# A change to a kernel

A Trainium2 kernel in raw Bass. Each change is traced through the code before it is run; then its result is given, and at the end why.

## The inputs

From the reference program:

~~~python
D_MODEL = 1024
BATCH = 1
SEQ = 1024
DEPTH = 2
DEC_BATCH = 8
DEC_SEQ = 4
PAST_LEN = 512
PAGE_SIZE = 128
N_EVEN = (DEPTH + 1) // 2
N_ODD = DEPTH // 2
RET_H = 4
RET_DK = 128
RET_DV = 128
RET_CHUNK = 128
ROPE_BASE = 10000.0
ATT_H = 4
ATT_DH = 128
ATT_BLOCK = 128
IDX_H = 8
IDX_DIM = 64
TOPK_MAX = 256
REL_BUCKETS = 32
REL_MAX_DIST = 128
POOL_WINDOWS = (2, 4, 8, 16)
POOL_GROUPS = 4
POOL_DIM = D_MODEL // 2
POOL_GC = POOL_DIM // POOL_GROUPS
POOL_PAST = 15
D_INNER = D_MODEL // 2
SSM_P = 64
SSM_H = D_INNER // SSM_P
SSM_G = 2
SSM_N = 128
CONV_W = 4
CONV_DIM = D_INNER + 2 * SSM_G * SSM_N
SSD_CHUNK = 128
FF_DIM = -(-8 * D_MODEL // (3 * 256)) * 256
EPS = 1e-6
EVEN_SPLITS = (RET_H * RET_DK, RET_H * RET_DK, RET_H * RET_DV, RET_H * RET_DV,
               ATT_H * ATT_DH, ATT_H * ATT_DH, ATT_H * ATT_DH, IDX_H * IDX_DIM, IDX_DIM, IDX_H)
EVEN_PROJ = sum(EVEN_SPLITS)
ODD_SPLITS = (POOL_DIM, D_INNER, CONV_DIM, SSM_H)
ODD_PROJ = sum(ODD_SPLITS)
~~~

The reference program's inputs, by name, type and shape:

~~~text
x_prompt: float32 [1, 1024, 1024]
x_sample: float32 [8, 4, 1024]
cache_k: float32 [1, 40, 128, 4, 128]
cache_v: float32 [1, 40, 128, 4, 128]
cache_kidx: float32 [1, 40, 128, 64]
state_ret: float32 [1, 8, 4, 128, 128]
state_pool: float32 [1, 8, 15, 512]
state_conv: float32 [1, 8, 3, 1024]
state_ssm: float32 [1, 8, 8, 64, 128]
page_table: int32 [8, 4]
norm_mix: float32 [2, 1024]
norm_ffn: float32 [2, 1024]
w_in_even: float32 [1, 1024, 4168]
w_out_even: float32 [1, 1024, 1024]
q_norm: float32 [1, 128]
k_norm: float32 [1, 128]
rel_bias: float32 [32, 4]
w_in_odd: float32 [1, 1024, 2056]
w_out_odd: float32 [1, 1024, 1024]
pool_w: float32 [1, 4, 128, 128]
pool_scale: float32 [1, 512]
conv_w: float32 [1, 4, 1024]
conv_b: float32 [1, 1024]
dt_bias: float32 [1, 8]
a_log: float32 [1, 8]
d_skip: float32 [1, 8]
ssm_norm: float32 [1, 512]
w_gate: float32 [2, 1024, 2816]
w_up: float32 [2, 1024, 2816]
w_down: float32 [2, 2816, 1024]
~~~

## The kernel

This version passes the check below. Parts that the changes do not touch are left out, as marked.

~~~python
import math
from contextlib import ExitStack
import numpy as np
import concourse.bass as bass
from concourse import mybir
F32 = mybir.dt.float32
F32R = mybir.dt.float32r
I32 = mybir.dt.int32
U32 = mybir.dt.uint32
ALU = mybir.AluOpType
ACT = mybir.ActivationFunctionType
AX = mybir.AxisListType
P = 128
D = 1024
KD = D // P
SEQ = 1024
NB, NT = 8, 4
NS = NB * NT
T = SEQ + NS
# ... lines 20 to 32 left out
PW = 512
# ... lines 34 to 36 left out
CW = 4
CD = 1024
# ... lines 39 to 119 left out
def build_program(nc, ins, outs, const_dram, place, kept):
    with ExitStack() as whole:
        g = Room()
        g.nc = nc
        g.ins, g.outs = ins, outs
# ... lines 125 to 128 left out
        g.sem = new_semaphore
        g.slot_sems = lambda name, n: [new_semaphore(f"{name}{i}") for i in range(n)]
        g.ps = whole.enter_context(nc.psum_tensor("ps", [P, 8, 512], F32))
# ... lines 132 to 135 left out
        def scratch(name, shape):
            return nc.dram_tensor(name, shape, F32).ap()
# ... lines 138 to 141 left out
        def room(stack, name, shape, dt=F32, side=None):
            return stack.enter_context(nc.sbuf_tensor(name, shape, dt, side=side))
        g.room = room
# ... lines 145 to 190 left out
def stage_load(g):
# ... lines 192 to 194 left out
    with ExitStack() as st:
        ring = g.room(st, "x_rows", [P, 3, D])
        block = st.enter_context(nc.Block())
        @block.sync
        def _(sp):
            sp.dma_start(g.cst[:, :], g.const_dram[:, 0:g.kept]).then_inc(consts_in, 16)
            for t in range(TILES):
                if t >= 3:
                    sp.wait_ge(rows_turned, 2 * (t - 2))
                src = g.ins["x_prompt"][0, t * P:(t + 1) * P, :] if t < SMP else \
                    g.ins["x_sample"].rearrange("b t d -> (b t) d")
                sp.dma_start(ring[0:rows(t), t % 3, :], src).then_inc(rows_in[t % 3], 16)
        @block.gpsimd
        def _(pool):
            for n, (w, l) in enumerate((("norm_mix", 0), ("norm_mix", 1), ("norm_ffn", 0), ("norm_ffn", 1))):
                with nc.allow_non_contiguous_dma("a vector of 1024 across the partitions"):
                    pool.dma_start(g.gain[:, n, :], g.ins[w][l].rearrange("(k p) -> p k", p=P)).then_inc(gains_in, 16)
            pool.wait_ge(gains_in, 64)
# ... lines 213 to 227 left out
        def _(dve):
            for n in range(2 * TILES):
                t, half = n // 2, n % 2
                dve.wait_ge(rows_turned, n + 1)
                dve.tensor_copy(g.xt[:, 4 * half:4 * half + 4, t * P:t * P + rows(t)],
                                g.ps[:, n % 4, :].rearrange("p (k i) -> p k i", k=4)[:, :, 0:rows(t)]
                                ).then_inc(rows_placed, 1)
# ... lines 235 to 239 left out
        n_scalar, n_tensor, n_vector, _ = split_norm(g, which, tag, sq, total[:, :])
        block = st.enter_context(g.nc.Block())
        @block.sync
        def _(sp):
            if spill:
                for k in range(KD):
                    sp.dma_start(g.xt_spill[:, k, :], g.xt[:, k, :]).then_inc(spilled, 16)
                sp.wait_ge(spilled, 16 * KD)
        @block.scalar
        def _(act):
            n_scalar(act)
        @block.tensor
        def _(pe):
            n_tensor(pe)
        @block.vector
        def _(dve):
            n_vector(dve)
def stage_index(g):
    nc = g.nc
    w_in, w_rounded, w_split = g.slot_sems("ix_weights", 2), g.sem("ix_rounded"), g.sem("ix_split")
# ... lines 260 to 262 left out
    projected, copied = g.sem("ix_projected"), g.sem("ix_copied")
    stored = g.sem("ix_stored")
    scored, rectified, weighted = g.sem("ix_scored"), g.sem("ix_rectified"), g.sem("ix_weighted")
    pages_turned, pages_placed = g.sem("ix_turned"), g.sem("ix_placed")
    chain = g.sem("ix_chain")
# ... lines 268 to 272 left out
    with ExitStack() as st:
# ... lines 274 to 293 left out
        block = st.enter_context(nc.Block())
# ... lines 295 to 318 left out
        def _(pool):
            pool.memset(qz[:, :, :, :, :], 0.0).then_inc(placed_rows, 1)
            pool.wait_ge(table_in, 16)
            pool.tensor_scalar(ids[:, :], table[:, :], float(PAGE), g.c("page_row"), ALU.mult, ALU.add
                               ).then_inc(placed_rows, 1)
            pool.wait_ge(placed_rows, 2)
            for n in range(NB * NPAGE):
                for c in range(2):
                    pool.indirect_dma_start(out=pages[:, n, c, :], out_offset=None, in_=key_rows,
                                            in_offset=bass.IndirectOffsetOnAxis(ap=ids[:, n:n + 1], axis=0)
                                            ).then_inc(w_pages, 16)
# ... lines 330 to 428 left out
        def _(dve):
            done = [0]
            def link(op):
                done[0] += 1
                op.then_inc(chain, 1)
                dve.wait_ge(chain, done[0])
# ... lines 435 to 503 left out
def stage_project_even(g):
    nc = g.nc
    projected, copied = g.sem("pe_projected"), g.sem("pe_copied")
    w_in, w_rounded, w_split = g.sem("pe_weights"), g.sem("pe_rounded"), g.sem("pe_split")
    stored = g.slot_sems("pe_stored", 4)
    found, replaced = g.sem("pe_found"), g.sem("pe_replaced")
    with ExitStack() as st:
# ... lines 511 to 515 left out
        block = st.enter_context(nc.Block())
# ... lines 517 to 566 left out
        def _(pool):
            for n in range(EVEN_TM * KD):
                m, k = n // KD, n % KD
                pool.wait_ge(w_rounded, n + 1)
                pool.tensor_tensor(wl[:, m % 2, k, :], w[:, k, :], wh[:, m % 2, k, :].bitcast(F32), ALU.subtract
                                   ).then_inc(w_split, 1)
        @block.vector
        def _(dve):
            done = [0, 0]
# ... lines 576 to 591 left out
def stage_retention(g):
# ... lines 593 to 598 left out
    turned, copied, scored, masked, made, state = (g.sem(f"rt_{n}") for n in
                                                   ("turned", "copied", "scored", "masked", "made", "state"))
    s_turned, s_copied, s_laid, s_scored, s_masked, s_made, s_out, s_kv, s_kv_read = (
        g.sem(f"rt_s_{n}") for n in ("turned", "copied", "laid", "scored", "masked", "made", "out", "kv", "kv_read"))
    gated, mixed, placed, state_out, chain = (g.sem(f"rt_{n}") for n in
                                              ("gated", "mixed", "placed", "state_out", "chain"))
    rms_ready, root_ready = g.sem("rt_rms"), g.sem("rt_root")
    with ExitStack() as st:
# ... lines 607 to 624 left out
        block = st.enter_context(nc.Block())
        ident = g.c("ident")
# ... lines 627 to 629 left out
        def src(m):
            return g.proj[m, 0:SEQ, :].rearrange("(c p) n -> p c n", p=P)
        def rotate(engine, which, link):
            buf, decay, done = ((q, "ret_q", q_rotated), (k, "ret_k", k_rotated))[which]
# ... lines 634 to 636 left out
            def group(n):
# ... lines 638 to 641 left out
                first, second = part[:, :, :, 0, :], part[:, :, :, 1, :]
# ... lines 643 to 675 left out
        def _(pool):
            done = [0]
            def link(op):
                done[0] += 1
                op.then_inc(k_chain, 1)
                pool.wait_ge(k_chain, done[0])
# ... lines 682 to 799 left out
        def _(dve):
            done = [0]
            def link(op):
                done[0] += 1
                op.then_inc(chain, 1)
                dve.wait_ge(chain, done[0])
# ... lines 806 to 853 left out
def stage_attention_prep(g):
    nc = g.nc
    zeroed, q_in, k_in, v_in, small_in = (g.sem(f"ap_{n}") for n in ("zeroed", "q_in", "k_in", "v_in", "small_in"))
    rms, root, chain = g.sem("ap_rms"), g.sem("ap_root"), g.sem("ap_chain")
    normed_q, normed_k, stored = g.sem("ap_normed_q"), g.sem("ap_normed_k"), g.sem("ap_stored")
    turned, placed = g.sem("ap_turned"), g.sem("ap_placed")
    bias_made, bias_read, bias_out, hank_in = (g.sem(f"ap_bias_{n}") for n in ("made", "read", "out", "in"))
    with ExitStack() as st:
# ... lines 862 to 868 left out
        block = st.enter_context(nc.Block())
# ... lines 870 to 896 left out
        def _(pool):
            for buf in (q, k, g.va):
                pool.memset(buf[:, SMP, :], 0.0).then_inc(zeroed, 1)
# ... lines 900 to 915 left out
        def _(act):
            act.wait_ge(bias_made, 1)
            act.copy(row[:, :], g.ps[0:H, 7, 0:384]).then_inc(bias_read, 1)
            for n in range(2):
                act.wait_ge(rms, n + 1)
                act.activation(ms[:, n, :], ms[:, n, :], ACT.Sqrt).then_inc(root, 1)
            for n, (which, t) in enumerate(jobs):
                act.wait_ge(turned, n + 1)
                act.copy((g.qt, g.kt)[which][:, :, t * P:t * P + rows(t)],
                         g.ps[:, n % 4, :].rearrange("p (h i) -> p h i", h=H)[:, :, 0:rows(t)]).then_inc(placed, 1)
        @block.vector
        def _(dve):
            done = [0]
            def link(op):
                done[0] += 1
                op.then_inc(chain, 1)
                dve.wait_ge(chain, done[0])
# ... lines 933 to 936 left out
            for n, (buf, arrived, normed) in enumerate(((k, k_in, normed_k), (q, q_in, normed_q))):
# ... lines 938 to 941 left out
                dve.tensor_scalar(ms[:, n, :], ms[:, n, :], 1.0 / P, EPS, ALU.mult, ALU.add).then_inc(rms, 1)
# ... lines 943 to 956 left out
def stage_attention_prompt(g):
    nc = g.nc
    logits, summed, negated, powered, total, scaled = (g.sem(f"at_{n}") for n in
                                                       ("logits", "masked", "negated", "powered", "total", "scaled"))
    turned, copied, made, placed = (g.sem(f"at_{n}") for n in ("turned", "copied", "made", "placed"))
    units = [(t, h) for t in range(SMP) for h in range(H)]
    with ExitStack() as st:
# ... lines 964 to 968 left out
        block = st.enter_context(nc.Block())
# ... lines 970 to 974 left out
        def _(sp):
            with nc.allow_non_contiguous_dma("a small table"):
                sp.dma_start(table[:, :], g.ins["page_table"].rearrange("b n -> (b n)").partition_broadcast(P)
                             ).then_inc(table_in, 16)
        @block.gpsimd
        def _(pool):
            pool.wait_ge(table_in, 16)
            pool.tensor_scalar(g.ids[:, :], table[:, :], float(PAGE), g.c("page_row"), ALU.mult, ALU.add
                               ).then_inc(ids_ready, 1)
            pool.wait_ge(ids_ready, 1)
            for b in range(HELD):
                gather_pages(g, pool, "cache_k", b, g.k_in[b])
# ... lines 987 to 989 left out
        def _(pe):
            def logit(n):
                t, h = units[n]
                b0 = 2 * (n % 2)
                if n >= 2:
                    pe.wait_ge(summed, n - 1)
# ... lines 996 to 1004 left out
            def turn(n, m):
                t, h = units[n]
                pe.wait_ge(scaled, n + 1)
                for j0 in range(0, t + 1, 4):
# ... lines 1009 to 1013 left out
                    last.then_inc(turned, 1)
# ... lines 1015 to 1033 left out
        def _(act):
            def drain(n, m):
# ... lines 1036 to 1038 left out
                for j0 in range(0, t + 1, 4):
                    nb = min(4, t + 1 - j0)
                    act.wait_ge(turned, m + 1)
# ... lines 1042 to 1053 left out
        def _(dve):
# ... lines 1055 to 1057 left out
            def mask(n):
# ... lines 1059 to 1063 left out
                if n >= 3:
                    dve.wait_ge(turned, banks(n - 2))
                dve.tensor_tensor_reduce(lg[:, n % 3, 0:keys], two, chosen, 1.0, -3e38, ALU.add, ALU.max,
                                         stat[:, n % 3, 0:1]).then_inc(summed, 1)
                dve.wait_ge(summed, n + 1)
# ... lines 1069 to 1088 left out
def stage_attention_sample(g):
    nc = g.nc
    cleared, rb_in = g.sem("as_cleared"), g.sem("as_rb_in")
    k_in, v_in = g.k_in, g.slot_sems("as_v_in", NB)
    laid, turned, placed, logits = (g.sem(f"as_{n}") for n in ("laid", "turned", "placed", "logits"))
    masked, negated, powered, scaled = (g.sem(f"as_{n}") for n in ("masked", "negated", "powered", "scaled"))
    p_turned, p_placed, made, chain = (g.sem(f"as_{n}") for n in ("p_turned", "p_placed", "made", "chain"))
    ptz_cleared, out_read, out_turned = g.sem("as_ptz_cleared"), g.sem("as_out_read"), g.sem("as_out_turned")
    with ExitStack() as st:
# ... lines 1098 to 1108 left out
        block = st.enter_context(nc.Block())
        @block.sync
        def _(sp):
            with nc.allow_non_contiguous_dma("small tables"):
                for t in range(NT):
                    sp.dma_start(rb[32 * t:32 * t + 32, :], g.ins["rel_bias"]).then_inc(rb_in, 16)
        @block.gpsimd
        def _(pool):
            pool.memset(qz[:, :, :, :, :, :], 0.0).then_inc(cleared, 1)
            for n in range(HELD, 2 * NB):
                before = n - HELD
                if before < NB:
                    pool.wait_ge(turned, H * (before + 1))
                else:
                    pool.wait_ge(made, before - NB + 1)
                if n < NB:
                    gather_pages(g, pool, "cache_k", n, k_in[n])
                else:
                    gather_pages(g, pool, "cache_v", n - NB, v_in[n - NB])
        @block.tensor
        def _(pe):
# ... lines 1130 to 1135 left out
            for b in range(NB):
                pe.wait_ge(k_in[b], 16 * NPAGE)
                for h in range(H):
# ... lines 1139 to 1144 left out
                    last.then_inc(turned, 1)
# ... lines 1146 to 1157 left out
            pe.transpose(g.ps[0:NS, 7, 0:P], lg[:, PAST:KEYS], g.c("ident")).then_inc(p_turned, 1)
# ... lines 1159 to 1171 left out
        def _(act):
            for n in range(NB * H):
                b, h = n // H, n % H
                act.wait_ge(turned, n + 1)
                if b >= 2:
                    act.wait_ge(logits, b - 1)
                act.copy(kts[:, b % 2, h, :], g.ps[:, n % 4, :]).then_inc(placed, 1)
            act.wait_ge(negated, 1)
            act.activation(lg[:, :], lg[:, :], ACT.Exp, bias=stat[:, 1:2], accum_out=stat[:, 2:3]
                           ).then_inc(powered, 1)
        @block.vector
        def _(dve):
            done = [0]
            def link(op):
                done[0] += 1
                op.then_inc(chain, 1)
                dve.wait_ge(chain, done[0])
# ... lines 1189 to 1191 left out
            dve.wait_ge(cleared, 1)
# ... lines 1193 to 1218 left out
def stage_project_out(g, weight, tag, reload):
    nc = g.nc
    x_in, made, added = (g.sem(f"{tag}_{n}") for n in ("stream", "made", "added"))
    w_in, w_rounded, w_split = g.slot_sems(f"{tag}_weights", 2), g.sem(f"{tag}_w_rounded"), g.sem(f"{tag}_w_split")
    rounded, split = g.sem(f"{tag}_rounded"), g.sem(f"{tag}_split")
    with ExitStack() as st:
# ... lines 1225 to 1227 left out
        block = st.enter_context(nc.Block())
        @block.sync
        def _(sp):
            for m in range(KD):
                if m >= 2:
                    sp.wait_ge(w_split, m - 1)
                sp.dma_start(w[:, m % 2, :].rearrange("p (k n) -> p k n", k=KD),
                             weight[:, m * P:(m + 1) * P].rearrange("(k p) n -> p k n", p=P)
                             ).then_inc(w_in[m % 2], 16)
        @block.gpsimd
        def _(pool):
            if reload:
                for k in range(KD):
                    pool.dma_start(g.xt[:, k, :], g.xt_spill[:, k, :]).then_inc(x_in, 16)
        @block.tensor
        def _(pe):
            for m in range(KD):
                pe.wait_ge(w_split, m + 1)
                if m >= 2:
                    pe.wait_ge(added, m - 1)
                for k in range(KD):
                    if m == 0:
                        pe.wait_ge(split, k + 1)
                    cols = slice(k * P, (k + 1) * P)
                    last = split_passes(g, pe, 4 * (m % 2), wh[:, m % 2, cols], wl[:, m % 2, cols], g.hh[:, k, :],
                                        g.hl[:, k, :], k == 0, k == KD - 1)
                last.then_inc(made, 1)
        @block.scalar
        def _(act):
            def high(m):
                act.wait_ge(w_in[m % 2], 16 * (m // 2 + 1))
                if m >= 2:
                    act.wait_ge(made, m - 1)
                act.copy(wh[:, m % 2, :], w[:, m % 2, :]).then_inc(w_rounded, 1)
            act.copy(g.hh[:, 0, :], g.ht[:, 0, :]).then_inc(rounded, 1)
            high(0)
            for k in range(1, KD):
                act.copy(g.hh[:, k, :], g.ht[:, k, :]).then_inc(rounded, 1)
            for m in range(1, KD):
                high(m)
        @block.vector
        def _(dve):
# ... lines 1270 to 1280 left out
            for m in range(KD):
# ... lines 1282 to 1287 left out
                dve.tensor_tensor(xv, g.ps[:, 4 * (m % 2):4 * (m % 2) + 3, 0:THIRD], xv, ALU.add).then_inc(added, 1)
def split_norm(g, which, tag, sq, total):
    squared, added, summed, mean_ready, root_ready, inverted = (
        g.sem(f"{tag}_{n}") for n in ("squared", "added", "summed", "mean", "root", "inverse"))
    scaled, rounded, normed = g.sem(f"{tag}_scaled"), g.sem(f"{tag}_rounded"), g.sem(f"{tag}_normed")
    def scalar(act):
# ... lines 1294 to 1299 left out
        for k in range(KD):
            act.wait_ge(scaled, k + 1)
            act.copy(g.hh[:, k, :], sq[:, k % 2, :]).then_inc(rounded, 1)
    def tensor(pe):
# ... lines 1304 to 1307 left out
        last.then_inc(summed, 1)
    def vector(dve):
        for k in range(KD):
# ... lines 1311 to 1313 left out
            else:
                dve.wait_ge(added, k)
                dve.tensor_tensor(total, total, sq[:, k % 2, :], ALU.add).then_inc(added, 1)
        dve.wait_ge(summed, 1)
        dve.tensor_scalar(total.rearrange("p (c n) -> p c n", c=3), g.ps[:, 0:3, 0:THIRD], 1.0 / D, EPS,
                          ALU.mult, ALU.add).then_inc(mean_ready, 1)
# ... lines 1320 to 1335 left out
def split_passes(g, pe, b0, weight_high, weight_low, high, low, first, final, out_rows=P):
# ... lines 1337 to 1341 left out
def stage_ffn(g, layer):
# ... lines 1343 to 1353 left out
    with ExitStack() as st:
# ... lines 1355 to 1361 left out
        block = st.enter_context(nc.Block())
# ... lines 1363 to 1375 left out
        def _(sp):
            def load(kind, x, first=False):
                if not first:
                    sp.wait_ge(split[kind], x)
                if kind == "D":
                    c, half = x
                    src = source["D"][bass.ds(c * 2 * P, 2 * P), half * 512:(half + 1) * 512]
                    sp.dma_start(raw["D"].rearrange("p (k n) -> p k n", k=2),
                                 src.rearrange("(k p) n -> p k n", p=P)).then_inc(raw_in["D"], 16)
# ... lines 1385 to 1454 left out
        def _(act):
            def high(kind, x, first=False):
# ... lines 1457 to 1459 left out
                act.copy(wh[kind][:, :], raw[kind]).then_inc(rounded[kind], 1)
            def activate(f, first=False):
# ... lines 1462 to 1464 left out
                act.activation(thirds(gate), g.ps[:, 0:3, 0:THIRD], ACT.Silu).then_inc(silu, 1)
            def hid(par, half, f):
                act.wait_ge(joined, f + 1)
                act.copy(hidh[:, par, half, :], prod).then_inc(hid_high, 1)
# ... lines 1469 to 1490 left out
        def _(dve):
# ... lines 1492 to 1507 left out
            def add(c, half):
                for m in range(4):
                    dve.wait_ge(made["D"], 8 * c - 7 + 4 * half + m)
                    xv = thirds(g.xt[:, 4 * half + m, :])
                    dve.tensor_tensor(xv, g.ps[:, 3 * (m % 2):3 * (m % 2) + 3, 0:THIRD], xv, ALU.add
                                      ).then_inc(added, 1)
            def chunk(c, par):
# ... lines 1515 to 1518 left out
                join(2 * c, first=at(c, 0))
                low("U", 2 * c + 1)
                hid(par, 0, 2 * c)
                if not at(c, 0):
                    add(c, 0)
# ... lines 1524 to 1530 left out
                if not at(c, 0):
                    add(c, 1)
# ... lines 1533 to 1536 left out
            for half in range(2):
                low("D", 2 * CHUNKS - 2 + half)
                add(CHUNKS, half)
def stage_store(g):
    nc = g.nc
    turned, copied, stored = g.sem("out_turned"), g.sem("out_copied"), g.slot_sems("out_stored", 4)
    with ExitStack() as st:
        ring = g.room(st, "out_rows", [P, 4, 512])
        block = st.enter_context(nc.Block())
        @block.tensor
        def _(pe):
            for n in range(2 * TILES):
                t, half = n // 2, n % 2
                if n >= 4:
                    pe.wait_ge(copied, n - 3)
                for k in range(4):
                    last = pe.transpose(g.ps[0:rows(t), n % 4, k * P:(k + 1) * P],
                                        g.xt[:, 4 * half + k, t * P:t * P + rows(t)], g.c("ident"))
                last.then_inc(turned, 1)
        @block.vector
        def _(dve):
            for n in range(2 * TILES):
                t = n // 2
                dve.wait_ge(turned, n + 1)
                if n >= 4:
                    dve.wait_ge(stored[n % 4], 16 * (n // 4))
                dve.tensor_copy(ring[0:rows(t), n % 4, :], g.ps[0:rows(t), n % 4, :]).then_inc(copied, 1)
        @block.sync
        def _(sp):
            for n in range(2 * TILES):
                t, half = n // 2, n % 2
                sp.wait_ge(copied, n + 1)
                dst = g.outs["y_prompt"][0, t * P:(t + 1) * P, half * 512:(half + 1) * 512] if t < SMP else \
                    g.outs["y_sample"].rearrange("b t d -> (b t) d")[:, half * 512:(half + 1) * 512]
                sp.dma_start(dst, ring[0:rows(t), n % 4, :]).then_inc(stored[n % 4], 16)
            for slot in range(4):
                sp.wait_ge(stored[slot], 16 * len(range(slot, 2 * TILES, 4)))
XW = CW - 1 + SEQ + NB * (CW - 1 + NT)
UW = PPAST + SEQ
def stage_odd(g, keep):
    with ExitStack() as st:
        g.z = g.room(st, "od_z", [P, TILES, 512], F32, "right")
        g.dt = g.room(st, "od_dt", [P, TILES, SH], F32, "right")
        g.xb = g.room(st, "od_xb", [P, CD // P, XW], F32, "right")
        with ExitStack() as pool_room:
            g.up = g.room(pool_room, "od_up", [P, 4, UW], F32, "right")
            g.us = g.room(pool_room, "od_us", [P, 4, PPAST + NT, NB], F32, "right")
            with ExitStack() as normed:
                g.halves(normed, "odd")
                stage_norm(g, 1, "n2")
# ... lines 1587 to 1593 stand in the diff
def stage_odd_project(g):
    nc = g.nc
    made, copied = g.sem("op_made"), g.sem("op_copied")
    w_in, w_rounded, w_split = (g.sem(f"op_{n}") for n in ("weights", "rounded", "split"))
# ... lines 1598 to 1606 stand in the diff
    def width(m):
        return P if m < NF - 1 else SH
    with ExitStack() as st:
        w = g.room(st, "op_w", [P, KD * P])
        wh = g.room(st, "op_wh", [P, 2, KD * P], F32R)
        wl = g.room(st, "op_wl", [P, 2, KD * P], F32R)
# ... lines 1613 to 1618 stand in the diff
            for m in range(NF):
                if m >= 1:
                    sp.wait_ge(w_split, m)
                with nc.allow_non_contiguous_dma("the last block has eight columns"):
                    sp.dma_start(w[:, 0:KD * width(m)].rearrange("p (k n) -> p k n", k=KD),
                                 weight[:, first_col(m):first_col(m) + width(m)].rearrange("(k p) n -> p k n", p=P)
                                 ).then_inc(w_in, 16)
# ... lines 1626 to 1637 stand in the diff
                pe.wait_ge(copied, m + 1)
                for b in range(3):
                    n = 3 * (m - ZF) + b
                    if n >= 2:
                        pe.wait_ge(placed, n - 1)
                    for t in range(4 * b, min(4 * b + 4, TILES)):
                        at = (t - 4 * b) * P
                        last = pe.transpose(g.ps[0:rows(t), 3 + 4 * (n % 2), at:at + width(m)],
                                            zt[0:width(m), t * P:t * P + rows(t)],
                                            g.c("ident")[0:width(m), 0:width(m)])
                    last.then_inc(turned, 1)
            for m in range(NF):
# ... lines 1650 to 1654 left out
                    last = split_passes(g, pe, 4 * (m % 2), wh[:, m % 2, cols], wl[:, m % 2, cols], g.hh[:, k, :],
                                        g.hl[:, k, :], k == 0, k == KD - 1, width(m))
                last.then_inc(made, 1)
                if m == 4:
                    pe.wait_ge(hist_in, 32)
                    for n in range(12):
                        if n >= 2:
                            pe.wait_ge(hist_placed, n - 1)
                        src, r = (hu[:, n * P:(n + 1) * P], UROWS) if n < 4 else (hx[:, (n - 4) * P:(n - 3) * P], XROWS)
# ... lines 1664 to 1669 stand in the diff
        @block.scalar
        def _(act):
            def high(m):
                act.wait_ge(w_in, 16 * (m + 1))
# ... lines 1674 to 1683 stand in the diff
                if m < ZF:
                    if m < 4:
                        dst, at = g.up[:, m, :], PPAST
                        smp = g.us[:, m, PPAST:PPAST + NT, :]
                    else:
                        dst, at = g.xb[:, m - 4, :], CW - 1
                        smp = g.xb[:, m - 4, CW - 1 + SEQ:XW].rearrange("p (r b) -> p r b", b=NB)[:, CW - 1:, :]
                    act.copy(dst[:, at:at + 2 * THIRD].rearrange("p (c n) -> p c n", c=2), g.ps[:, b0:b0 + 2, 0:THIRD])
                    act.copy(dst[:, at + 2 * THIRD:at + SEQ], g.ps[:, b0 + 2, 0:third])
                    act.copy(smp, g.ps[:, b0 + 2, third:THIRD].rearrange("p (b t) -> p t b", b=NB)
# ... lines 1694 to 1706 stand in the diff
                dve.wait_ge(w_rounded, m + 1)
# ... lines 1708 to 1714 stand in the diff
                        dve.wait_ge(hist_turned, n + 1)
                        if n < 4:
                            dst = g.us[:, n, 0:PPAST, :]
                            src = g.ps[:, 3 + 4 * (n % 2), 0:UROWS].rearrange("p (b r) -> p r b", b=NB)
                        else:
# ... lines 1720 to 1728 stand in the diff
                for b in range(3):
                    n = 3 * (m - ZF) + b
                    dve.wait_ge(turned, n + 1)
                    at, tiles = (m - ZF) * P, slice(4 * b, min(4 * b + 4, SMP))
                    room = g.z[:, :, at:at + P] if m < NF - 1 else g.dt
                    src = g.ps[:, 3 + 4 * (n % 2), :].rearrange("p (t i) -> p t i", t=4)[:, :, 0:width(m)]
                    if b < 2:
                        dve.tensor_copy(room[:, tiles, :], src).then_inc(placed, 1)
                    else:
                        dve.tensor_copy(room[0:NS, SMP, :], src[0:NS, 0, :]).then_inc(placed, 1)
def stage_pool(g):
    nc = g.nc
    w_in, diff, mixed, placed = (g.sem(f"po_{n}") for n in ("weights", "diff", "mixed", "placed"))
    turned, copied, stored, chain = (g.sem(f"po_{n}") for n in ("turned", "copied", "stored", "chain"))
    with ExitStack() as st:
# ... lines 1744 to 1746 left out
        ssum = g.room(st, "po_ssum", [P, 2, PPAST + NT, NB])
        d = g.room(st, "po_d", [P, 2, T])
        tail = g.room(st, "po_tail", [NS, 2, PW])
        block = st.enter_context(nc.Block())
        @block.sync
        def _(sp):
            sp.dma_start(pw[:, :, :], g.ins["pool_w"][0].rearrange("g c d -> c g d")).then_inc(w_in, 16)
            with nc.allow_non_contiguous_dma("a vector of 512 across the partitions"):
                sp.dma_start(scale[:, :], g.ins["pool_scale"][0].rearrange("(g p) -> p g", p=P)).then_inc(w_in, 16)
            sp.dma_start(g.outs["pool_sample"][0][:, 0:PPAST - NT, :], g.ins["state_pool"][0][:, NT:PPAST, :]
                         ).then_inc(stored, 16)
            sp.wait_ge(copied, 2)
            sp.dma_start(g.outs["pool_prompt"][0, 0], tail[0:PPAST, 0, :]).then_inc(stored, 16)
            for t in range(NT):
                sp.dma_start(g.outs["pool_sample"][0][:, PPAST - NT + t, :], tail[t * NB:(t + 1) * NB, 1, :]
                             ).then_inc(stored, 16)
            sp.wait_ge(stored, 16 * (NT + 2))
        @block.tensor
        def _(pe):
            for m in range(4):
                pe.transpose(g.ps[0:PPAST, 6, m * P:(m + 1) * P], g.up[:, m, SEQ:UW], g.c("ident"))
                last = pe.transpose(g.ps[0:NS, 7, m * P:(m + 1) * P], g.us[:, m, PPAST:, :].rearrange("p t b -> p (t b)"),
                                    g.c("ident"))
            last.then_inc(turned, 1)
            pe.wait_ge(w_in, 32)
# ... lines 1772 to 1780 left out
        def _(act):
            act.wait_ge(turned, 1)
            act.copy(tail[0:PPAST, 0, :], g.ps[0:PPAST, 6, :]).then_inc(copied, 1)
            act.copy(tail[0:NS, 1, :], g.ps[0:NS, 7, :]).then_inc(copied, 1)
            act.wait_ge(w_in, 32)
            for m in range(4):
                act.wait_ge(mixed, m + 1)
                act.activation(g.ht[:, m, :].rearrange("p (c n) -> p c n", c=3),
                               g.ps[:, 3 * (m % 2):3 * (m % 2) + 3, 0:THIRD], ACT.Copy, scale=scale[:, m:m + 1]
                               ).then_inc(placed, 1)
        @block.vector
        def _(dve):
            done = [0]
            def link(op):
                done[0] += 1
                op.then_inc(chain, 1)
                dve.wait_ge(chain, done[0])
            for m in range(4):
# ... lines 1799 to 1802 left out
                src, ssrc = g.up[:, m, :], g.us[:, m, :, :]
                for s in range(m + 1):
# ... lines 1805 to 1807 left out
                    dve.tensor_tensor(dst[:, lo:UW], src[:, lo:UW], src[:, lo - sh:UW - sh], ALU.add)
                    link(dve.tensor_tensor(sdst[:, lo:, :], ssrc[:, lo:, :], ssrc[:, lo - sh:PPAST + NT - sh, :],
                                           ALU.add))
                    src, ssrc = dst, sdst
                head = g.c("pool_head")[:, m * PPAST:(m + 1) * PPAST]
                link(dve.tensor_tensor(src[:, PPAST:2 * PPAST], src[:, PPAST:2 * PPAST], head, ALU.mult))
                inv = 1.0 / 2 ** (m + 1)
                dve.tensor_tensor(d[:, m % 2, 0:PPAST], src[:, PPAST:2 * PPAST], g.up[:, m, PPAST:2 * PPAST],
                                  ALU.subtract)
                dve.scalar_tensor_tensor(out=d[:, m % 2, PPAST:SEQ], in0=src[:, 2 * PPAST:UW], scalar=inv,
                                         in1=g.up[:, m, 2 * PPAST:UW], op0=ALU.mult, op1=ALU.subtract)
# ... lines 1819 to 1888 stand in the diff
    turned, copied = g.sem("sd_turned"), g.sem("sd_copied")
    dt_abs, dt_exp, dt_one, dt_log, dt_ready = (g.sem(f"sd_dt_{n}") for n in ("abs", "exp", "one", "log", "ready"))
    cum, cum_ready, powers = g.sem("sd_cum"), g.sem("sd_cum_ready"), g.sem("sd_powers")
    spread_done, decay, weighted, xs, xs_w = (g.sem(f"sd_{n}") for n in ("spread", "decay", "weighted", "xs", "xs_w"))
    made, state, chain = g.sem("sd_made"), g.sem("sd_state"), g.sem("sd_chain")
    st_in, st_turned, st_placed = g.slot_sems("sd_st_in", 2), g.sem("sd_st_turned"), g.sem("sd_st_placed")
    s_laid, s_xw, s_up, s_new = (g.sem(f"sd_s_{n}") for n in ("laid", "xw", "up", "new"))
    tables_ready, cum_high, cum_split, negative = (g.sem(f"sd_{n}") for n in
                                                   ("tables", "cum_high", "cum_split", "negative"))
# ... lines 1898 to 1903 left out
    with ExitStack() as st:
# ... lines 1905 to 1913 left out
        csth = g.room(st, "sd_cst_high", [SH, T], F32R)
        cstl = g.room(st, "sd_cst_low", [SH, T], F32R)
# ... lines 1916 to 1932 left out
        block = st.enter_context(nc.Block())
        ident = g.c("ident")
        def heads(ap):
            return ap.rearrange("p (h e) -> p h e", h=SH)
        state_rows = g.ins["state_ssm"][0].rearrange("b h p n -> b (h p) n")
        out_rows = g.outs["ssm_sample"][0].rearrange("b h p n -> b (h p) n")
        @block.sync
        def _(sp):
            with nc.allow_non_contiguous_dma("small vectors"):
                for n, name in enumerate(("dt_bias", "a_log", "d_skip")):
                    sp.dma_start(rowv[:, n, :], g.ins[name][0].partition_broadcast(P)).then_inc(small_in, 16)
                sp.dma_start(gains[:, :], g.ins["ssm_norm"][0].rearrange("(k p) -> p k", p=P)).then_inc(small_in, 16)
# ... lines 1945 to 1948 left out
            for n in range(NB + 1):
                sp.wait_ge(o_copied, n + 1)
                dst = g.outs["ssm_prompt"][0, 0].rearrange("h p n -> (h p) n") if n == 0 else out_rows[n - 1]
# ... lines 1952 to 1955 left out
        def _(pool):
# ... lines 1957 to 1959 left out
            pool.memset(wend[:, SMP, :], 0.0).then_inc(cleared, 1)
            pool.tensor_copy(onesr[:, :], g.c("ones")[0:SH, :])
            pool.tensor_copy(identr[:, :], ident)
# ... lines 1963 to 1996 left out
        def _(pe):
            pe.wait_ge(cleared, 1)
            for t in range(TILES):
# ... lines 2000 to 2004 left out
                last.then_inc(turned, 1)
# ... lines 2006 to 2107 left out
        def _(act):
# ... lines 2109 to 2114 left out
            for t in range(TILES):
                act.wait_ge(turned, t + 1)
                act.copy(g.xtm[0:rows(t), t, :], g.ps[0:rows(t), 2 * (t % 2), :]).then_inc(copied, 1)
                act.copy(g.btm[0:rows(t), t, :], g.ps[0:rows(t), 2 * (t % 2) + 1, 0:256]).then_inc(copied, 1)
            act.activation(g.z[:, :, :], g.z[:, :, :], ACT.Silu).then_inc(gate_ready, 1)
# ... lines 2120 to 2135 left out
            for n in range(NB + 1):
# ... lines 2137 to 2141 left out
                act.copy(nat[:, n % 2, :, :].rearrange("p c n -> p (c n)"), g.ps[:, 6 + n % 2, :]).then_inc(o_copied, 1)
# ... lines 2143 to 2151 left out
        def _(dve):
            done = [0]
            def link(op):
                done[0] += 1
                op.then_inc(chain, 1)
                dve.wait_ge(chain, done[0])
# ... lines 2158 to 2162 left out
            dve.tensor_scalar(tmp[:, :, :], tmp[:, :, :], 1.0, None, ALU.add).then_inc(dt_one, 1)
# ... lines 2164 to 2174 left out
            dve.wait_ge(cleared, 1)
# ... lines 2176 to 2213 left out
            for c in range(TILES):
# ... lines 2215 to 2217 left out
                if c < SMP:
                    dve.wait_ge(updated, c + 1)
                    if c >= 1:
                        link(dve.tensor_tensor(heads(h0[:, :]), heads(h0[:, :]), spread(eend[:, c, :], 1, SP), ALU.mult))
                        dve.tensor_tensor(h0[:, :], g.ps[:, 5, :], h0[:, :], ALU.add).then_inc(state, 1)
# ... lines 2223 to 2227 left out
                if c >= 1:
                    link(dve.tensor_tensor(heads(t1[0:n, :]), heads(g.ps[0:n, 4, :]), spread(ex[0:n, c, :], 1, SP),
                                           ALU.mult))
                    dve.tensor_tensor(t1[0:n, :], g.ps[0:n, 3, :], t1[0:n, :], ALU.add).then_inc(y_read, 1)
# ... lines 2232 to 2242 left out
            for b in range(NB):
# ... lines 2244 to 2249 left out
                dve.tensor_tensor(hs[:, b, :], g.ps[:, b % 2, :], hs[:, b, :], ALU.add).then_inc(s_new, 1)
            dve.tensor_scalar(rs[:, :], rs[:, :], 1.0 / 256, EPS, ALU.mult, ALU.add).then_inc(rms, 1)
# ... lines 2252 to 2267 left out
def kernel(**inputs):
# ... lines 2269 to 2273 left out
    arrays, ins, outs = {}, {}, {}
    for name in _INS:
        a = _np.ascontiguousarray(inputs[name])
        arrays[f"in_{name}_dram"] = a
        ins[name] = nc.dram_tensor(f"in_{name}_dram", a.shape, _mybir.dt.from_np(a.dtype), kind="ExternalInput").ap()
# ... lines 2279 to 2281 left out
    for name, shape in _OUTS:
        outs[name] = nc.dram_tensor(f"out_{name}_dram", shape, _mybir.dt.float32, kind="ExternalOutput").ap()
# ... lines 2284 to 2286 left out
~~~

## The check

Each version is built for the chip and then run in the instruction-level simulator with its race detector on. The run must end, and the outputs must be finite and agree with the reference within bounds. A version can fail by a data race, a semaphore race, a deadlock, NaN or inf, wrong values, a read of memory that it has not written, or a refusal by the build. The simulator fills memory that was never written with NaN and refuses most reads of bytes that still belong to an earlier tile.

## Change 1, to the kernel above

~~~diff
--- before.py
+++ after.py
@@ -1587,7 +1587,6 @@
                 stage_odd_project(g)
             g.ht = g.room(keep, "ht_odd", [P, KD, T])
             stage_pool(g)
-        stage_conv(g)
         g.xtm = g.room(st, "od_xtm", [P, TILES, 512])
         g.btm = g.room(st, "od_btm", [P, TILES, 2 * SN])
         stage_ssd(g)
@@ -1598,9 +1597,13 @@
     hist_in, hist_turned, hist_placed, cleared = (g.sem(f"op_{n}") for n in
                                                   ("hist_in", "hist_turned", "hist_placed", "cleared"))
     turned, placed = g.sem("op_turned"), g.sem("op_placed")
+    taps_in, tail_turned, tail_copied, tail_stored = (g.sem(f"op_{n}") for n in
+                                                      ("taps", "tail_turned", "tail_copied", "tail_stored"))
+    summed, rectified, chain = g.sem("op_summed"), g.sem("op_silu"), g.sem("op_chain")
     weight = g.ins["w_in_odd"][0]
     NF = 17
     ZF = 12
+    MT = CD // P
     UROWS, XROWS = NB * PPAST, NB * (CW - 1)
     def first_col(m):
         return m * P if m < 4 else ODD_XBC + (m - 4) * P if m < ZF else ODD_Z + (m - ZF) * P if m < NF - 1 else ODD_DT
@@ -1613,6 +1616,9 @@
         hu = g.room(st, "op_hu", [UROWS, PW])
         zt = g.room(st, "op_zt", [P, T])
         hx = zt[0:XROWS, 0:CD]
+        tail = zt[0:XW - SEQ, 0:CD]
+        taps = g.room(st, "op_taps", [P, MT, CW + 1])
+        acc = g.z[:, :, :].rearrange("p t n -> p (t n)")[:, 0:2 * T].rearrange("p (s n) -> p s n", s=2)
         block = st.enter_context(nc.Block())
         @block.sync
         def _(sp):
@@ -1626,12 +1632,24 @@
                 if m == 1:
                     sp.dma_start(hu[:, :], g.ins["state_pool"][0].rearrange("b r c -> (b r) c")).then_inc(hist_in, 16)
                     sp.dma_start(hx, g.ins["state_conv"][0].rearrange("b r c -> (b r) c")).then_inc(hist_in, 16)
+                    with nc.allow_non_contiguous_dma("vectors of 1024 across the partitions"):
+                        for j in range(CW):
+                            sp.dma_start(taps[:, :, j], g.ins["conv_w"][0][j].rearrange("(k p) -> p k", p=P)
+                                         ).then_inc(taps_in, 16)
+                        sp.dma_start(taps[:, :, CW], g.ins["conv_b"][0].rearrange("(k p) -> p k", p=P)
+                                     ).then_inc(taps_in, 16)
         @block.gpsimd
         def _(pool):
             pool.memset(g.up[:, :, 0:PPAST], 0.0)
             pool.memset(g.xb[:, :, 0:CW - 1], 0.0)
             pool.memset(g.z[:, SMP, :], 0.0)
             pool.memset(g.dt[:, SMP, :], 0.0).then_inc(cleared, 1)
+            pool.wait_ge(tail_copied, MT)
+            pool.dma_start(g.outs["conv_prompt"][0, 0], tail[0:CW - 1, :]).then_inc(tail_stored, 16)
+            for t in range(1, NT):
+                first = CW - 1 + (CW - 1 + t) * NB
+                pool.dma_start(g.outs["conv_sample"][0][:, t - 1, :], tail[first:first + NB, :]).then_inc(tail_stored, 16)
+            pool.wait_ge(tail_stored, 16 * NT)
         @block.tensor
         def _(pe):
             def turn(m):
@@ -1664,6 +1682,15 @@
                         pe.transpose(g.ps[:, 3 + 4 * (n % 2), 0:r], src, g.c("ident")[0:r, 0:r]
                                      ).then_inc(hist_turned, 1)
                     pe.wait_ge(hist_placed, 12)
+                if 5 <= m < 5 + MT:
+                    i = m - 5
+                    pe.wait_ge(copied, m)
+                    if i >= 2:
+                        pe.wait_ge(tail_copied, i - 1)
+                    pe.transpose(g.ps[0:XW - SEQ, 3 + 4 * (i % 2), 0:P], g.xb[:, i, SEQ:XW], g.c("ident")
+                                 ).then_inc(tail_turned, 1)
+                if m == ZF:
+                    pe.wait_ge(tail_copied, MT)
                 if m > ZF:
                     turn(m - 1)
             turn(NF - 1)
@@ -1674,10 +1701,18 @@
                 if m >= 2:
                     act.wait_ge(made, m - 1)
                 act.copy(wh[:, m % 2, 0:KD * width(m)], w[:, 0:KD * width(m)]).then_inc(w_rounded, 1)
+            def store_tail(i):
+                if i == 0:
+                    act.wait_ge(hist_turned, 12)
+                act.wait_ge(tail_turned, i + 1)
+                act.copy(tail[:, i * P:(i + 1) * P], g.ps[0:XW - SEQ, 3 + 4 * (i % 2), 0:P]).then_inc(tail_copied, 1)
             high(0)
             high(1)
             act.wait_ge(cleared, 1)
             for m in range(NF):
+                if 6 <= m < 6 + MT:
+                    act.wait_ge(summed, m - 5)
+                    act.activation(g.xb[:, m - 6, 0:T], acc[:, m % 2, :], ACT.Silu).then_inc(rectified, 1)
                 act.wait_ge(made, m + 1)
                 b0 = 4 * (m % 2)
                 third = SEQ - 2 * THIRD
@@ -1694,13 +1729,16 @@
                              ).then_inc(copied, 1)
                 else:
                     if m == ZF:
-                        act.wait_ge(hist_turned, 12)
+                        store_tail(MT - 1)
+                        act.wait_ge(tail_stored, 16 * NT)
                     else:
                         act.wait_ge(turned, 3 * (m - ZF))
                     act.copy(zt[0:width(m), :].rearrange("p (c n) -> p c n", c=3),
                              g.ps[0:width(m), b0:b0 + 3, 0:THIRD]).then_inc(copied, 1)
                 if m + 2 < NF:
                     high(m + 2)
+                if 5 <= m < 4 + MT:
+                    store_tail(m - 5)
         @block.vector
         def _(dve):
             def low(m):
@@ -1708,7 +1746,33 @@
                 part = slice(0, KD * width(m))
                 dve.tensor_tensor(wl[:, m % 2, part], w[:, part], wh[:, m % 2, part].bitcast(F32), ALU.subtract
                                   ).then_inc(w_split, 1)
-            for m in range(7):
+            done = [0]
+            def link(op):
+                done[0] += 1
+                op.then_inc(chain, 1)
+                dve.wait_ge(chain, done[0])
+            def convolve(i):
+                dve.wait_ge(copied, i + 5)
+                if i == 0:
+                    dve.wait_ge(hist_placed, 12)
+                if i >= 2:
+                    dve.wait_ge(rectified, i - 1)
+                out, souts = acc[:, i % 2, 0:SEQ], acc[:, i % 2, SEQ:T].rearrange("p (b t) -> p t b", b=NB)
+                sample = g.xb[:, i, CW - 1 + SEQ:XW].rearrange("p (r b) -> p r b", b=NB)
+                for j in range(CW):
+                    tap = taps[:, i, j:j + 1]
+                    src, ssrc = g.xb[:, i, j:j + SEQ], sample[:, j:j + NT, :]
+                    if j == 0:
+                        dve.tensor_scalar(out, src, tap, taps[:, i, CW:CW + 1], ALU.mult, ALU.add)
+                        link(dve.tensor_scalar(souts, ssrc, tap, taps[:, i, CW:CW + 1], ALU.mult, ALU.add))
+                    else:
+                        dve.scalar_tensor_tensor(out=out, in0=src, scalar=tap, in1=out, op0=ALU.mult, op1=ALU.add)
+                        last = dve.scalar_tensor_tensor(out=souts, in0=ssrc, scalar=tap, in1=souts, op0=ALU.mult,
+                                                        op1=ALU.add)
+                        if j < CW - 1:
+                            link(last)
+                last.then_inc(summed, 1)
+            for m in range(6):
                 low(m)
                 if m == 5:
                     for n in range(12):
@@ -1720,9 +1784,12 @@
                             dst = g.xb[:, n - 4, CW - 1 + SEQ:XW].rearrange("p (r b) -> p r b", b=NB)[:, 0:CW - 1, :]
                             src = g.ps[:, 3 + 4 * (n % 2), 0:XROWS].rearrange("p (b r) -> p r b", b=NB)
                         dve.tensor_copy(dst, src).then_inc(hist_placed, 1)
-            for m in range(7, ZF + 2):
+            dve.wait_ge(cleared, 1)
+            dve.wait_ge(taps_in, 16 * (CW + 1))
+            for m in range(6, ZF + 2):
                 low(m)
-            dve.wait_ge(cleared, 1)
+                convolve(m - 6)
+            dve.wait_ge(rectified, MT)
             for m in range(ZF, NF):
                 if m + 2 < NF:
                     low(m + 2)
@@ -1819,70 +1886,6 @@
                 dve.scalar_tensor_tensor(out=d[:, m % 2, SEQ:T].rearrange("p (b t) -> p t b", b=NB),
                                          in0=ssrc[:, PPAST:, :], scalar=inv, in1=g.us[:, m, PPAST:, :],
                                          op0=ALU.mult, op1=ALU.subtract).then_inc(diff, 1)
-def stage_conv(g):
-    nc = g.nc
-    w_in, turned, copied, stored = (g.sem(f"cv_{n}") for n in ("weights", "turned", "copied", "stored"))
-    summed, rectified, chain = g.sem("cv_summed"), g.sem("cv_silu"), g.sem("cv_chain")
-    MT = CD // P
-    with ExitStack() as st:
-        taps = g.room(st, "cv_taps", [P, MT, CW + 1])
-        acc = g.room(st, "cv_acc", [P, 2, T])
-        tail = g.room(st, "cv_tail", [NS, 2, CD])
-        block = st.enter_context(nc.Block())
-        @block.sync
-        def _(sp):
-            with nc.allow_non_contiguous_dma("vectors of 1024 across the partitions"):
-                for j in range(CW):
-                    sp.dma_start(taps[:, :, j], g.ins["conv_w"][0][j].rearrange("(k p) -> p k", p=P)
-                                 ).then_inc(w_in, 16)
-                sp.dma_start(taps[:, :, CW], g.ins["conv_b"][0].rearrange("(k p) -> p k", p=P)).then_inc(w_in, 16)
-            sp.wait_ge(copied, 2)
-            sp.dma_start(g.outs["conv_prompt"][0, 0], tail[0:CW - 1, 0, :]).then_inc(stored, 16)
-            for t in range(1, NT):
-                sp.dma_start(g.outs["conv_sample"][0][:, t - 1, :], tail[t * NB:(t + 1) * NB, 1, :]).then_inc(stored, 16)
-            sp.wait_ge(stored, 16 * NT)
-        def sample(m):
-            return g.xb[:, m, CW - 1 + SEQ:XW].rearrange("p (r b) -> p r b", b=NB)
-        @block.tensor
-        def _(pe):
-            for m in range(MT):
-                pe.transpose(g.ps[0:CW - 1, m // 4, (m % 4) * P:(m % 4 + 1) * P], g.xb[:, m, SEQ:SEQ + CW - 1],
-                             g.c("ident"))
-                last = pe.transpose(g.ps[0:NS, 2 + m // 4, (m % 4) * P:(m % 4 + 1) * P], g.xb[:, m, SEQ + (CW - 1) * (NB + 1):XW], g.c("ident"))
-            last.then_inc(turned, 1)
-        @block.scalar
-        def _(act):
-            act.wait_ge(turned, 1)
-            act.copy(tail[0:CW - 1, 0, :].rearrange("p (c n) -> p c n", c=2), g.ps[0:CW - 1, 0:2, :]).then_inc(copied, 1)
-            act.copy(tail[0:NS, 1, :].rearrange("p (c n) -> p c n", c=2), g.ps[0:NS, 2:4, :]).then_inc(copied, 1)
-            for m in range(MT):
-                act.wait_ge(summed, m + 1)
-                act.activation(g.xb[:, m, 0:T], acc[:, m % 2, :], ACT.Silu).then_inc(rectified, 1)
-        @block.vector
-        def _(dve):
-            done = [0]
-            def link(op):
-                done[0] += 1
-                op.then_inc(chain, 1)
-                dve.wait_ge(chain, done[0])
-            dve.wait_ge(w_in, 16 * (CW + 1))
-            for m in range(MT):
-                if m >= 2:
-                    dve.wait_ge(rectified, m - 1)
-                out, souts = acc[:, m % 2, 0:SEQ], acc[:, m % 2, SEQ:T].rearrange("p (b t) -> p t b", b=NB)
-                for j in range(CW):
-                    tap = taps[:, m, j:j + 1]
-                    src, ssrc = g.xb[:, m, j:j + SEQ], sample(m)[:, j:j + NT, :]
-                    if j == 0:
-                        dve.tensor_scalar(out, src, tap, taps[:, m, CW:CW + 1], ALU.mult, ALU.add)
-                        link(dve.tensor_scalar(souts, ssrc, tap, taps[:, m, CW:CW + 1], ALU.mult, ALU.add))
-                    else:
-                        dve.scalar_tensor_tensor(out=out, in0=src, scalar=tap, in1=out, op0=ALU.mult, op1=ALU.add)
-                        last = dve.scalar_tensor_tensor(out=souts, in0=ssrc, scalar=tap, in1=souts, op0=ALU.mult,
-                                                        op1=ALU.add)
-                        if j < CW - 1:
-                            link(last)
-                last.then_inc(summed, 1)
 def stage_ssd(g):
     nc = g.nc
     small_in, cleared = g.sem("sd_small"), g.sem("sd_cleared")
~~~

### Trace

1. The diff, hunk by hunk.
 - `stage_odd`: drops the `stage_conv(g)` call.
 - `stage_odd_project` head: seven new semaphores and `MT = 8`.
 - Rooms: `tail` is a view of `zt[0:59, 0:1024]`, `taps` is new, and `acc` is a view of the first 2112 elements per partition of `g.z`.
 - SP, `m == 1`: five tap DMAs onto `taps_in`.
 - Pool: waits `tail_copied`, four output DMAs, waits `tail_stored`.
 - PE: one transpose per block for m = 5..12 into bank 3 or 7, and a wait at m = 12.
 - ACT: `store_tail`, a Silu for m = 6..13, and changed waits at m = 12.
 - DVE: `convolve(i)` after `low(m)` for m = 6..13; the `cleared` wait moves up.
 - `stage_conv` is deleted.

2. Shapes. `XW = 3 + 1024 + 8*7 = 1083`, so `XW - SEQ = 59`. T is 1056. `zt` is [128, 1056] and holds [59, 1024]. `g.z` has 9*512 = 4608 elements per partition. `acc` covers 0..2111, that is tiles 0 to 4. Pool's `memset(g.z[:, SMP, :])` starts at 4096, so the two do not overlap.

3. Tail rows. Block columns 1024..1026 are the last three prompt values, since the prompt begins at column 3. They become rows 0..2, matching `tail[0:CW - 1, :]`. Column 1027 + 8r + b becomes row 3 + 8r + b. New token t has r = 3 + t, so `first = 3 + (3 + t)*8` gives 35, 43, 51. The last slice is 51..58, within 59. The removed code started at SEQ + 27 and used rows t*8 + b, which is the same column.

4. PE transpose operands. `in_` is [128, 59] and the output is `ps[0:59, bank, 0:128]` with the 128-wide identity, which is the form `stage_pool` uses on `g.up`. Are all 59 columns written? History rows r = 0..2 come from DVE, and PE passes `pe.wait_ge(hist_placed, 12)` at m = 4. Prompt and sample columns come from ACT iteration m = 4 + i. With m = 5 + i, `pe.wait_ge(copied, m)` means iterations 0..m-1 are copied, including 4 + i. ACT makes three copies with only the last incrementing. The Trainium skill's PSUM page says ScalarE queues are strict FIFO and that an engine-attached update fires on completion, so the third copy's increment covers the earlier two. Closed.

5. PSUM banks. Matmuls use 0-2 or 4-6, tails use 3 or 7. For i = 0 and 1, the history readers of 3 and 7 are finished by `hist_placed` 12. For i = 2, `tail_copied >= 1` frees bank 3. For i = 7, `tail_copied >= 6` covers copy 5 in bank 7. `turn(12)` is issued at m = 13, after the m = 12 wait for `tail_copied` 8. No bank is shared by two engines at once.

6. Does Silu overwrite columns still being transposed? It writes `g.xb[:, i, 0:T]`, up to column 1055, overlapping the tail columns 1024..1055. Silu i is in ACT iteration i + 6. `store_tail(i)` stands at the end of iteration i + 5 for i = 0..6 and waits `tail_turned` i + 1. For i = 7, `store_tail(MT - 1)` is in iteration 12 and Silu 7 in iteration 13. The transpose is therefore complete first. DVE's reads of the block end before `summed` i + 1, which ACT waits as `m - 5`. Closed.

7. `zt` is shared by `hx`, `tail` and the later z blocks. `store_tail(0)` waits `hist_turned` 12, so PE has finished with `hx`; PE itself had waited `hist_in` 32, so the DMA write has landed. Before the first z copy at m = 12, ACT waits `tail_stored` 64. Pool issues 1 + 3 = 4 DMAs, 64 in all, after `tail_copied` 8. The wait takes the full sum, so a mixed partial count cannot satisfy it.

8. `acc` is in `g.z`. `convolve(i)` uses slot i%2; Silu at m reads `acc[:, m % 2]` for i = m - 6, the same parity. For i = 2, `rectified >= 1` frees slot 0; for i = 7, `rectified >= 6` covers i = 5. Both 0:SEQ and SEQ:T are fully written at j = 0. DVE waits `rectified` 8 before it writes z tiles over the area. Closed.

9. `convolve` inputs and order on DVE. Zero columns 0..2 come from Pool, covered by `dve.wait_ge(cleared, 1)`. Taps: five DMAs give 80, equal to `16 * (CW + 1)`. Block i needs `copied` i + 5; i = 0 also waits `hist_placed` 12, and later ones follow it. The VectorE page warns that the DRAIN does not make a same-engine read-after-write safe. Each j < 3 ends in `link`, whose increment stands on the second op, and the FIFO puts the first op's completion before it. The final j increments `summed`. `chain` is used only by `link`, so its count follows `done[0]` exactly. Operands are SBUF fp32 starting at partition 0, and the two pointer scalars share a dtype.

10. Deadlock, early trip m = 5, 6. DVE does `low(0..5)` and the history, then `low(6)`, which needs `high(6)` from ACT iteration 4. `convolve(0)` needs `copied` 5, also iteration 4. ACT iteration 5 copies, runs `high(7)` (needs `w_in` 128, from SP after `w_split` 7 = `low(6)`), then `store_tail(0)`. PE at m = 5 gives `made` 6 and the transpose, needing `w_split` 6, given by `low(5)`, and `copied` 5. ACT iteration 6 waits `summed` 1. No cycle.

11. Middle trip m = 9. DVE `low(9)` needs `high(9)` from ACT iteration 7. `convolve(3)` needs `copied` 8 (iteration 7) and `rectified` 2 (Silu 1, start of iteration 7). ACT iteration 9 waits `summed` 4, which is this convolution. PE at m = 9 needs `w_split` 10, given by `low(9)` before the convolution. Its tail i = 4 needs `copied` 9 (iteration 8) and `tail_copied` 3 (`store_tail(2)`, iteration 7). No cycle.

12. Last trips. ACT iteration 12 runs Silu 6, waits `made` 13, then `store_tail(7)` needs `tail_turned` 8. PE increments `made` 13 before that transpose, which needs `copied` 12 and `tail_copied` 6, both earlier. Pool then stores, and ACT goes on to `high(14)`, whose `w_in` needs `w_split` 14 from `low(13)`. `low(13)` needs `high(13)` of iteration 11. `convolve(7)` needs `copied` 12 and `rectified` 6, both by iteration 11. ACT iteration 13 does Silu 7 before its `turned` 3 wait. DVE then passes `rectified` 8, runs `low(14)` and starts placing, which lets PE finish `turn(12)`. No cycle.

13. Space and names. Seven `cv_` semaphores go and seven come. The new room is 8*5*4 = 160 bytes per partition; the complete total cannot be formed because constants and some rooms are left out. `stage_pool` works from `g.up` and `g.us` and shows no use of `g.xb`, so convolving before it does not alter its inputs. `stage_ssd` still finds rectified values in `g.xb[:, :, 0:T]`, under the same names.

14. Weighing. No data overlap, count or cycle stays open. The riskiest new access is Silu writing over `g.xb[:, i, 0:T]` while PE may still read columns from SEQ on; `act.wait_ge(tail_turned, i + 1)` in the preceding iteration closes it. The small unseen residue is SBUF space with 160 more bytes. The forecast is a pass.

Verdict before the run: it passes the check (chance of passing: 88 in 100).

### Result

The version passed the check.

## Why change 1 passed

A near version deadlocked:

~~~text
DeadlockException: Deadlock detected!
simulate(): machine quiescent with 24 timeline(s) still parked — deadlock:
  core 0 I-12579: parked on SemWait { wait: SyncWait { sync_type: semaphore, id: 114, ant_name: Some("op_split"), wait_mode: sem_ge_imm, wait_value: Some(15), wait_reg: None }, receive_overhead_ns: 0 }
  core 0 I-13678: parked on SemWait { wait: SyncWait { sync_type: semaphore, id: 111, ant_name: Some("op_copied"), wait_mode: sem_ge_imm, wait_value: Some(13), wait_reg: None }, receive_overhead_ns: 29 }
[cut]
~~~

From that version to this one:

~~~diff
--- before.py
+++ after.py
@@ -1639,10 +1639,4 @@
                         sp.dma_start(taps[:, :, CW], g.ins["conv_b"][0].rearrange("(k p) -> p k", p=P)
                                      ).then_inc(taps_in, 16)
-            sp.wait_ge(tail_copied, MT)
-            sp.dma_start(g.outs["conv_prompt"][0, 0], tail[0:CW - 1, :]).then_inc(tail_stored, 16)
-            for t in range(1, NT):
-                first = CW - 1 + (CW - 1 + t) * NB
-                sp.dma_start(g.outs["conv_sample"][0][:, t - 1, :], tail[first:first + NB, :]).then_inc(tail_stored, 16)
-            sp.wait_ge(tail_stored, 16 * NT)
         @block.gpsimd
         def _(pool):
@@ -1651,4 +1645,10 @@
             pool.memset(g.z[:, SMP, :], 0.0)
             pool.memset(g.dt[:, SMP, :], 0.0).then_inc(cleared, 1)
+            pool.wait_ge(tail_copied, MT)
+            pool.dma_start(g.outs["conv_prompt"][0, 0], tail[0:CW - 1, :]).then_inc(tail_stored, 16)
+            for t in range(1, NT):
+                first = CW - 1 + (CW - 1 + t) * NB
+                pool.dma_start(g.outs["conv_sample"][0][:, t - 1, :], tail[first:first + NB, :]).then_inc(tail_stored, 16)
+            pool.wait_ge(tail_stored, 16 * NT)
         @block.tensor
         def _(pe):
@@ -1711,4 +1711,7 @@
             act.wait_ge(cleared, 1)
             for m in range(NF):
+                if 6 <= m < 6 + MT:
+                    act.wait_ge(summed, m - 5)
+                    act.activation(g.xb[:, m - 6, 0:T], acc[:, m % 2, :], ACT.Silu).then_inc(rectified, 1)
                 act.wait_ge(made, m + 1)
                 b0 = 4 * (m % 2)
@@ -1737,7 +1740,4 @@
                 if 5 <= m < 4 + MT:
                     store_tail(m - 5)
-                if 6 <= m < 6 + MT:
-                    act.wait_ge(summed, m - 5)
-                    act.activation(g.xb[:, m - 6, 0:T], acc[:, m % 2, :], ACT.Silu).then_inc(rectified, 1)
         @block.vector
         def _(dve):
~~~

The riskiest place is the handover at `m == ZF`, where ACT waits `tail_stored` 64 before block 12 enters `zt`. That wait is safe because Pool issues the four stores, and after `cleared` its only condition is `tail_copied` 8. The other guard is that Silu 7 precedes ACT's `turned` 3 wait at m = 13. The third group of transposes in `turn(12)` needs `placed` 1, and DVE places only after `dve.wait_ge(rectified, MT)`.

The near version had the stores on SP, behind all 17 weight loads. Load 15 waits `op_split` 15, which is `low(14)`. DVE issues it after `rectified` 8, and Silu 7 stood at the end of ACT's iteration 13. ACT was still in iteration 12, waiting for the stores. The message fits: the `op_split` 15 wait is likely SP, and `op_copied` 13 is likely PE in `turn(12)`; the printed part does not name the engines. The deciding rule comes from the code: each engine's stream runs in order, so a wait closes a cycle if its increment depends on work behind it.

By the code, moving only the stores would leave a second cycle at `turned` 3, and moving only the Silu would leave the first cycle, since Silu 7, then at the head of iteration 13, and `high(14)` would both still stand behind ACT's store wait in iteration 12; neither was run.

On a chip. No chip run of this version is shown, and a pass in the simulator leaves that open.

The trace in hindsight. The forecast was right. Step 12 decided it: it takes the last trips in order, has Pool store without SP, and puts Silu 7 before the `turned` 3 wait. It does not spell out that `turned` 3 needs `placed` 1, the edge that makes the Silu's position matter. Step 11's `w_split` 10 for PE, and step 13's statements on the `stage_pool` and `stage_ssd` bodies, rest partly on left-out lines. The result settles the unseen space total in step 13: the build accepted it.

To carry over. When stores or activations are merged into a pipelined loop, follow each engine's last trips and check that every wait's increment does not depend on work queued behind that wait, including loads that share a queue with the stores.
